# A change to a kernel

A Trainium2 kernel in raw Bass for eight cores. Each change is traced through the code before it is run; then its result is given, and at the end why.

## The inputs

From the reference program:

~~~python
D_MODEL = 2048
BATCH = 2
SEQ = 4096
DEPTH = 2
N_MIXERS = 2
EPS = 1e-6
D_FF = 5632
GM_WIDTH = D_MODEL
CHUNK = 128
GM_GROUPS = 16
GM_GROUP_DIM = GM_WIDTH // GM_GROUPS
CONV_WIDTH = D_MODEL
CONV_K = 31
N_SUB = 3
N_MOD = 3
N_A = (DEPTH + 1) // 2
N_B = DEPTH // 2
kernel_name = "macaron_gmlp_conformer_hybrid"
def setup_inputs(seed: int = 0) -> dict:
    key = jax.random.key(seed)
    ks = jax.random.split(key, 24)
    D, F, E, C, H, L = D_MODEL, D_FF, GM_WIDTH, CONV_WIDTH, GM_GROUPS, CHUNK
    nrm = lambda k, shape, s: (jax.random.normal(k, shape, jnp.float32) * s).astype(jnp.float32)
    x = nrm(ks[0], (BATCH, SEQ, D), 1.0)
    c = nrm(ks[1], (BATCH, D), 1.0)
    ada_w = nrm(ks[2], (DEPTH, D, N_SUB * N_MOD * D), 0.1 * D ** -0.5)
    ada_b = nrm(ks[3], (DEPTH, N_SUB, N_MOD, D), 0.02).at[:, :, 2].add(1.0).reshape(DEPTH, N_SUB * N_MOD * D)
    norm_g = 1.0 + nrm(ks[4], (DEPTH, N_SUB, D), 0.02)
    ffn_w_in = nrm(ks[5], (DEPTH, 2, D, 2 * F), D ** -0.5)
    ffn_w_out = nrm(ks[6], (DEPTH, 2, F, D), F ** -0.5)
    gm_w_in = nrm(ks[7], (N_A, D, 2 * E), D ** -0.5)
    gm_ln_g = 1.0 + nrm(ks[8], (N_A, E), 0.02)
    gm_ln_b = nrm(ks[9], (N_A, E), 0.02)
    gm_ws = nrm(ks[10], (N_A, H, L, L), L ** -0.5)
    gm_bs = 1.0 + nrm(ks[11], (N_A, H, L), 0.02)
    gm_w_out = nrm(ks[12], (N_A, E, D), E ** -0.5)
    cv_w_in = nrm(ks[13], (N_B, D, 2 * C), D ** -0.5)
    cv_b_in = nrm(ks[14], (N_B, 2 * C), 0.02)
    cv_dw_w = nrm(ks[15], (N_B, CONV_K, C), CONV_K ** -0.5)
    cv_dw_b = nrm(ks[16], (N_B, C), 0.02)
    cv_ln_g = 1.0 + nrm(ks[17], (N_B, C), 0.02)
    cv_ln_b = nrm(ks[18], (N_B, C), 0.02)
    cv_w_out = nrm(ks[19], (N_B, C, D), C ** -0.5)
    cv_b_out = nrm(ks[20], (N_B, D), 0.02)
    final_g = 1.0 + nrm(ks[21], (D,), 0.02)
    return {"x": x, "c": c, "ada_w": ada_w, "ada_b": ada_b, "norm_g": norm_g,
            "ffn_w_in": ffn_w_in, "ffn_w_out": ffn_w_out,
            "gm_w_in": gm_w_in, "gm_ln_g": gm_ln_g, "gm_ln_b": gm_ln_b,
            "gm_ws": gm_ws, "gm_bs": gm_bs, "gm_w_out": gm_w_out,
            "cv_w_in": cv_w_in, "cv_b_in": cv_b_in, "cv_dw_w": cv_dw_w, "cv_dw_b": cv_dw_b,
            "cv_ln_g": cv_ln_g, "cv_ln_b": cv_ln_b, "cv_w_out": cv_w_out, "cv_b_out": cv_b_out,
            "final_g": final_g}
~~~

## The kernel

This version passes the check below. Parts that the changes do not touch are left out, as marked.

~~~python
import numpy as np
import concourse.bass as bass
import concourse.mybir as mybir
from concourse.bass_utils import run_bass_kernel_spmd
F32 = mybir.dt.float32
BF16 = mybir.dt.bfloat16
AF = mybir.ActivationFunctionType
ALU = mybir.AluOpType
D = 2048
FF = 5632
T = 1056
TV = 1054
TM = 1024
HALO = 30
NT = 3
TN = 352
NCORE = 8
EPS = 1e-6
KC = 16
NS = 6
PIECE = 4096
ACOL = 512
NADA = 3
GROUPS = [(0, 8), (8, 8), (16, 8), (24, 6), (30, 6), (36, 8)]
SUBS = [(0, 0), (0, 1), (0, 2), (1, 0), (1, 1), (1, 2)]
ADA_US = 2.6
ADA_BG_US = 3.4
CBS = [4, 5, 6, 7, 0, 1, 2, 3, 8, 9, 10, 11]
TWIN = 2
NCW = 5
UP = [2 * TN // 4, TN // 4]
N_PRO = 8 * KC
N_ADA = 6 * 12 * KC
LENT = 12
NB_V = 3
ADA_LAT = 7.0
SM = {}
# ... lines 38 to 42 left out
NSM = _o
def ada_order():
    out = []
    for (l, s) in SUBS:
        for cb in CBS:
            for kc in range(KC):
                out.append((l, s, cb, kc))
    return out
def piece_cols(spec):
    return GROUPS[spec[3]][1] * 512 if spec[0] == "fout" else 64 * 36 if spec[0] == "dw" else PIECE
def pack_piece(spec, inp):
    k = spec[0]
    def two_block(W, ca, cb_):
        a = W[:, ca:ca + 128].reshape(16, 128, 128)
        b = W[:, cb_:cb_ + 128].reshape(16, 128, 128)
        return np.concatenate([a, b], axis=2).transpose(1, 0, 2).reshape(128, PIECE)
    def rows_cols(W, r0, n, c0):
        blk = W[r0:r0 + n * 128, c0:c0 + 512].reshape(n, 128, 512)
        return blk.transpose(1, 0, 2).reshape(128, n * 512)
    if k == "fin":
        _, l, f, fc = spec
        return two_block(inp["ffn_w_in"][l, f], fc * 128, FF + fc * 128)
    if k == "fout":
        _, l, f, g, dq = spec
# ... lines 67 to 69 left out
        _, nt, kh = spec
        return rows_cols(inp["gm_w_in"][0], kh * 1024, 8, 2048 + nt * 512)
    if k == "gu":
        _, ep = spec
        return two_block(inp["gm_w_in"][0], ep * 256, ep * 256 + 128)
    if k == "go":
        _, g, dq = spec
        return rows_cols(inp["gm_w_out"][0], g * 1024, 8, dq * 512)
    if k == "ci":
        _, cc = spec
# ... lines 80 to 91 left out
        _, g, dq = spec
        return rows_cols(inp["cv_w_out"][0], g * 1024, 8, dq * 512)
    raise ValueError(spec)
class Order:
# ... lines 96 to 146 left out
    def emit(self, *step):
        self.steps.append(step)
    def count(self, name, by=1):
        self.counts[name] = self.counts.get(name, 0) + by
        return self.counts[name]
    def bank(self, b):
        k = self.uses[b]
        self.uses[b] += 1
        return b, k
    def zpair(self):
        i = self.kz % 2 * 2
        self.kz += 1
        return self.bank(i), self.bank(i + 1)
    def zone(self):
        self.kz1 += 1
        return self.bank((self.kz1 - 1) % 4)
    def ynext(self):
        self.ky += 1
        return self.bank(4 + (self.ky - 1) % 3)
    def tnext(self):
        i = self.kt % 3
        self.kt += 1
        return i, self.tf_gone[i]
    def once(self, *key):
        new = key not in self.seen
        self.seen.add(key)
        return new
    def pump(self):
        while self.piece_next < min(len(PIECES), self.piece_limit) and self.piece_next - NS < self.released:
            j = self.piece_next
            self.emit("piece", j, self.piece_gone.get(j - NS), self.gate)
            self.piece_next += 1
    def acquire(self, spec):
        i = self.piece_acq
        assert PIECES[i] == spec, (i, PIECES[i], spec)
        assert i < self.piece_next, "weights out of step at piece %d" % i
        self.piece_acq += 1
        return i
    def piece_wait(self, i):
        return ("ring%d" % (i % NS), 16 * (i // NS + 1)) if self.once("piece", i) else None
    def release(self, i, tok):
        self.piece_gone[i] = tok
        while self.released in self.piece_gone:
            self.released += 1
        self.pump()
# ... lines 192 to 223 left out
    def flush_late(self, force=None):
        for it in self.late:
            it[0] -= 1
        while self.late and (force is not None or self.late[0][0] <= 0):
            b, l, s, cb = self.late.pop(0)[1]
            y = self.ynext()
            n = self.count("mod") if cb // 4 == 1 or (cb // 4 == 2 and (l, s) != (0, 1)) else None
            self.emit("ada_out", b, l, s, cb, y)
            self.mod_at[l * 3 + s, cb] = (b, ("mod", n) if n else ("free%d" % y[0], y[1] + 1))
            self.block_at[b] = ("free%d" % y[0], y[1] + 1)
            self.ada_done_at = (l, s, CBS.index(cb))
    def ada_chain(self):
        while self.ada_use < N_ADA:
            l, s, cb, _ = self.ada_seq[self.ada_use]
            yield from self.ada_block(l, s, cb)
    def ada_step(self):
        g = self.ada_gen
        if g is None:
            return False
        self.ada_gen = None
        ok = next(g, "end") != "end"
        self.ada_gen = g if ok else None
        return ok
    def ada_until(self, done):
        while not done():
            if not self.ada_step():
                break
            if self.late and not done():
                self.flush_late(0)
        if not done():
            self.flush_late(0)
    def ada_done(self, l, s, k):
        return (l, s, k) <= self.ada_done_at
    def ada_ready(self, nidx):
        if nidx < 6:
            self.ada_until(lambda: self.ada_done(nidx // 3, nidx % 3, 7))
    def bg_step(self):
        while self.bgq:
            if next(self.bgq[0], "end") == "end":
                self.bgq.pop(0)
                continue
            return True
        return False
    def bg_drain(self):
        while self.bg_step():
            pass
    def tick(self, us, rate=1.0):
        if self.bgq:
            self.bgc += us * rate
            while self.bgq and self.bgc >= 1.0:
                self.bgc -= 1.0
                self.bg_step()
        else:
            self.bgc = 0.0
        self.now += us
        self.ada_credit = min(3.0, self.ada_credit + us / (ADA_BG_US if self.bgq else ADA_US))
        n = 0
        while self.ada_credit >= 1.0 and n < 3:
            late = self.ada_t.get(self.ada_use, 0.0) + ADA_LAT > self.now
            if self.ada_done(0, 0, 11) and (self.ada_hold or late):
                break
            self.ada_credit -= 1.0
            n += 1
            if not self.ada_step():
                self.ada_credit = 0.0
    def flush_pe(self, keep=0):
        while len(self.deferred) > keep:
            self.emit(*self.deferred.pop(0))
    def mod_wait(self, on, at):
        return at[1] if self.once(on, at) else None
    def stat(self, kc, ti):
        n = self.nsq
        self.nsq += 1
        self.emit("square", n, kc, ti, self.x_at.get((kc, ti)))
        self.deferred.append(("stat", n, kc, ti, self.nst))
    def root(self, ti):
        self.emit("root", ti, self.nsq, self.nst + 1)
        self.nst += 1
    def recip(self, ti):
        self.nrs += 1
        self.rs_at[ti] = self.nrs
        self.emit("recip", ti, self.nst, self.nrs)
    def norm_mul(self, idx, ti, kc, eng="pool"):
        n = self.nbuf_n
        self.nbuf_n += 1
        self.nmul[eng] += 1
        self.emit("norm_mul", eng, ti, kc, n, self.rs_at[ti])
        return (eng, self.nmul[eng], n)
    def norm_aff(self, idx, ti, kc, mul):
        eng, m, n = mul
        self.nh += 1
        assert self.nh == n + 1
        self.emit("norm_aff", idx, ti, kc, n, eng, m, self.mod_wait("act", max(self.mod_at[idx, kc // 4], self.mod_at[idx, 4 + kc // 4])))
        if idx == 4:
            on = "pool" if kc % 2 == 0 else "dve"
            self.count("x_bias_" + on)
            self.emit("x_bias", on, ti, kc, self.nh, self.mod_at[idx, 8 + kc // 4][1])
        self.h_at[idx, ti] = self.nh
    def norm_gen(self, idx, ti, on_kc=None, pre=False):
# ... lines 323 to 347 left out
    def final_gen(self, ti):
        self.root(ti)
        self.recip(ti)
        yield
        for kc in range(KC):
            self.emit("final", ti, kc, self.rs_at[ti])
            if kc % 4 == 3:
                self.emit("store", ti, kc // 4)
            yield
    def need_h(self, ti, what):
        while self.hstate[ti] != what:
            if not self.bg_step():
                assert self.hstate[ti] == what, (ti, what, self.hstate)
    def h_wait(self, idx, ti):
        return ("h", self.h_at[idx, ti]) if self.once("h", idx, ti) else None
    def mm16(self, idx, i, half, ti, bank):
        self.need_h(ti, idx)
        self.emit("mm16", bank, i, half, ti, self.piece_wait(i), self.h_wait(idx, ti))
        self.flush_late()
    def x_update(self, idx, dc, ti, bank):
        self.emit("x_update", idx, dc, ti, bank, self.mod_wait("dve", self.mod_at[idx, 8 + dc // 4]),
                  self.reloads[ti, dc // 4] if (ti, dc // 4) in self.reloads and self.once("x", idx, dc // 4, ti) else None)
        self.x_at[dc, ti] = ("free%d" % bank[0], bank[1] + 1)
    def out_unit(self, idx, i, n, dc, ti, chunks):
        bank = self.ynext()
        last = max(self.ab_at[c, ti] for c in chunks)
        self.emit("out", bank, i, n, dc, ti, chunks, self.piece_wait(i), last[1] if self.once("ab", last) else None)
        self.x_update(idx, dc, ti, bank)
        self.flush_late()
        return ("full%d" % bank[0], bank[1] + 1)
    def out_group(self, idx, spec_of, n, chunks):
        for dq in range(4):
            i = self.acquire(spec_of(dq))
            for d_ in range(4):
                for ti in range(NT):
                    tok = self.out_unit(idx, i, n, 4 * dq + d_, ti, chunks)
                    self.tick(n * 0.149, 0.0)
            self.release(i, tok)
    def next_norm(self, ti, start_norm):
        self.flush_pe(0)
        self.bg_drain()
        self.bgq.append(start_norm(ti))
        self.bg_step()
# ... lines 391 to 393 left out
        for ti in range(NT):
# ... lines 395 to 403 left out
    def enter_sub(self):
        self.flush_pe(0)
        if self.pend is not None:
            self.bg_drain()
            self.bgq.append(self.pend)
            self.pend = None
            self.bg_step()
    def ffn(self, l, s, on_next):
# ... lines 412 to 414 left out
        def in_unit(fc, ti, i, mid=None):
# ... lines 416 to 430 left out
        NFC = FF // 128
# ... lines 432 to 460 left out
                def pre(ti, mid):
                    for j in range(TWIN):
                        tok = in_unit(NFC - TWIN + j, ti, gin[j], mid=mid if j == 0 else None)
                        if ti == NT - 1:
                            self.release(gin[j], tok)
                self.out_tilewise(idx, spec_of, n, chunks, on_next, pre)
    def spill(self, ti, kc):
        if kc % 4 == 3:
            n = self.spills.get((ti, kc // 4), 0) + 16
            self.spills[ti, kc // 4] = n
            self.emit("spill", ti, kc // 4, self.nh, self.counts.get("x_bias_pool", 0), self.counts.get("x_bias_dve", 0))
    def reload(self, ti, q, *after):
        n = self.reloads.get((ti, q), (None, 0))[1] + 16
        self.reloads[ti, q] = ("reload%d_%d" % (ti, q), n)
        self.emit("reload", ti, q, self.spills[ti, q], after)
    def gm_kc(self, ti, kc):
        if ti < 2:
            self.spill(ti, kc)
        if ti == 1 and kc == 1:
            self.emit("wv3", self.h_at[1, 0])
        if ti == 1 and kc == KC - 1:
            self.emit("gbs")
    def cv_kc(self, ti, kc):
        self.spill(ti, kc)
    def gmlp(self, l, on_next):
        idx = l * 3 + 1
        got = [self.acquire(("gv", nt, kh)) for nt in range(3) for kh in range(2)]
        NCH = 9
# ... lines 489 to 513 left out
        def v_act(c, nt, z):
            self.emit("v_act", z, c, nt, self.count("bn"))
        def v_ln(c):
            j = c if c < NB_V else NB_V
            gone = vn_gone.get("b") if c >= NB_V or c == 0 else None
            self.emit("v_ln", c, self.counts["bn"], gone)
            for q in range(4):
                spq.append((q, c))
        def spatial():
            q, c = spq.pop(0)
            y = self.ynext()
            self.emit("spatial", y, q, c, qc_at if self.once("qc") else None)
            if q == 3 and (c == 0 or c >= NB_V):
                vn_gone["b"] = ("full%d" % y[0], y[1] + 1)
            self.sp_at = ("free%d" % y[0], y[1] + 1)
# ... lines 529 to 585 left out
        def pre(ti, mid):
            for j in range(2):
                for half in range(2):
                    tok = u_unit(12 + 2 * j + half, half, ti, gin[j])
                    if mid is not None and j == 0 and half == 0:
                        mid()
                if ti == NT - 1:
                    self.release(gin[j], tok)
        self.out_tilewise(idx, lambda dq: ("go", 1, dq), 8, list(range(8, 16)), on_next, pre)
    def conv(self, l, on_next):
        idx = l * 3 + 1
        i = self.acquire(("dw",))
        self.emit("taps", self.piece_wait(i), self.x_at[KC - 1, NT - 1])
        self.release(i, ("taps", 1))
        group_gone = {}
        y_made = {}
        yq_gone = {}
        acc_at = {}
        csq_gone = {}
        ngroup = [0]
        def build(n):
            for g in range(4):
                m = ngroup[0]
                self.emit("cw", m, group_gone.get(m - NCW))
                ngroup[0] += 1
        def y_back(n):
            self.emit("y_back", n, yq_gone.get(n - 2 if n < KC else max(n - 3, KC - 1)))
            self.emit("y_ends", n)
        def conv_mm(n):
            p = n // KC
            halves = [(0, 1), (2, 3)] if p == 0 else [(0, 1, 2, 3)]
            for groups in halves:
                y = self.ynext()
                self.emit("conv_mm", y, n, groups)
                for g in groups:
                    group_gone[4 * n + g] = ("full%d" % y[0], y[1] + 1)
                yq_gone[n] = ("full%d" % y[0], y[1] + 1)
                m = self.count("conv")
                before = self.counts.get("acc", 0)
                self.emit("conv_out", y, n, groups, m, self.spills[2 * p, n % KC // 4], csq_gone.get(m - 2), before)
                acc_at[p] = csq_gone[m] = self.count("acc", len(groups))
        def ln_gen(p):
            y1, y2 = self.ynext(), self.ynext()
            tb, gone = self.tnext()
            self.emit("ln_stat", p, y1, y2, tb, gone, acc_at[p])
            self.tf_gone[tb] = ("ln_root", p + 1)
            yield
            for cc in range(KC):
                self.emit("ln_out", p, cc)
                self.emit("h_out", KC * p + cc)
                if cc:
                    self.emit("h_back", p, cc - 1, in_over[p])
                if cc % 4 == 3:
                    for ti in ((0, 1) if p == 0 else (2,)):
                        self.reload(ti, cc // 4, ("ln_h", KC * p + cc + 1))
                yield
            self.emit("h_back", p, KC - 1, in_over[p])
            for ti in ((0, 1) if p == 0 else (2,)):
                self.hstate[ti] = "c"
        in_over = {}
        first = True
        build(0)
        for p, tl in enumerate(([0, 1], [2])):
            for cc in range(KC):
                n = KC * p + cc
                i = self.acquire(("ci", cc))
                for ti in tl:
                    lr = 0.85 if p == 0 else 0.21
                    za, zg = self.zpair()
                    self.mm16(idx, i, 0, ti, za)
                    if first:
# ... lines 657 to 668 left out
                    self.tick(2.4, lr)
                    in_over[p] = ("full%d" % zg[0], zg[1] + 1)
                self.emit("y_out", n, ("free%d" % za[0], za[1] + 1))
                self.release(i, in_over[p])
                behind = n - 1 if n <= KC else n - 2
                if behind >= 0 and n != KC + 1:
                    conv_mm(behind)
                    build(behind + 1)
                    self.tick(2.8 if n <= KC else 1.5, lr)
                if n == KC + 1:
                    self.bgq.append(ln_gen(0))
        y_back(2 * KC - 1)
        self.bg_drain()
        self.ada_until(lambda: self.ada_done(l, 1, 11))
        self.ada_ready(idx + 1)
        conv_mm(2 * KC - 2)
        build(2 * KC - 1)
        got = [self.acquire(("co", g, dq)) for dq in range(3) for g in range(2)]
        got += [None, None]
        for ti in range(NT):
            for dc in range(KC):
# ... lines 690 to 701 left out
                    self.ada_hold = ti == NT - 1
                self.stat(dc, ti)
                self.flush_pe(2)
                if ti == 0 and dc == 3:
                    conv_mm(2 * KC - 1)
                    self.emit("co_extra", yq_gone[2 * KC - 1])
                    self.bgq.append(ln_gen(1))
                self.tick(2.4, 0.85)
                if ti == NT - 1 and dc % 4 == 3 and dc < 12:
                    tok = ("full%d" % y[0], y[1] + 1)
# ... lines 712 to 783 left out
        self.emit("end")
    def done_blocks(self):
        return self.ada_done_at[2] + 1 if self.ada_done_at[0] >= 0 else 0
def piece_list():
    out = []
    for (l, s) in SUBS:
        f = s // 2
        if s != 1:
            nfc = 0
            for g, (f0, n) in enumerate(GROUPS):
                while nfc < min(FF // 128 - TWIN, f0 + 16):
                    out.append(("fin", l, f, nfc))
                    nfc += 1
                if g == len(GROUPS) - 1:
                    out += [("fin", l, f, FF // 128 - TWIN + j) for j in range(TWIN)]
                out += [("fout", l, f, g, dq) for dq in range(4)]
        elif l == 0:
            out += [("gv", nt, kh) for nt in range(3) for kh in range(2)]
            out += [("gu", ep) for ep in range(6)] + [("go", 0, dq) for dq in range(4)]
            out += [("gu", 6), ("gu", 7)] + [("go", 1, dq) for dq in range(4)]
        else:
            out += [("dw",)] + [("ci", cc) for cc in range(KC)] * 2
            out += [("co", g, dq) for dq in range(3) for g in range(2)]
    return out
PIECES = piece_list()
EXTRA = [("gv", 3, 0), ("gv", 3, 1), ("co", 0, 3), ("co", 1, 3)]
def unique_pieces():
    out = []
    for spec in PIECES + EXTRA:
        if spec not in out:
            out.append(spec)
    return out
def build_program():
# ... lines 817 to 820 left out
    xT_d = nc.dram_tensor("xT", [D, T], F32, kind="ExternalInput").ap()
    sm_d = nc.dram_tensor("smalls", [128, NSM], F32, kind="ExternalInput").ap()
    id_d = nc.dram_tensor("idmask", [128, 128], F32, kind="ExternalInput").ap()
    gws_d = nc.dram_tensor("gws", [128, 2048], F32, kind="ExternalInput").ap()
    gbs_d = nc.dram_tensor("gbs", [128, 2048], F32, kind="ExternalInput").ap()
    ada_d = nc.dram_tensor("adaw", [N_ADA, 128, ACOL], F32, kind="ExternalInput").ap()
    ws_d = nc.dram_tensor("wstream", [len(specs), 128, PIECE], F32, kind="ExternalInput").ap()
    cvc_d = nc.dram_tensor("cvconst", [128, 448], F32, kind="ExternalInput").ap()
    ysc_d = [nc.dram_tensor("yphase%d" % p, [KC, 4, 128, UP[p]], BF16).ap() for p in range(2)]
    hsc_d = [nc.dram_tensor("hphase%d" % p, [KC, 4, 128, UP[p]], BF16).ap() for p in range(2)]
    xsp_d = nc.dram_tensor("xspill", [NT, 128, KC * TN], F32).ap()
    out_d = nc.dram_tensor("outT", [D, T], F32, kind="ExternalOutput").ap()
    NB = 106416
    SB = nc.alloc_sbuf_tensor("SB", [128, NB], BF16)
    cur = [0]
    def carve(units, dt=BF16, at=None):
        if at is None:
            at = cur[0]
            cur[0] += (units + 15) // 16 * 16
            assert cur[0] <= NB, ("SBUF overflow", cur[0])
        ap = SB[:, at:at + units]
        if dt == F32:
            ap = ap.bitcast(F32)
        return ap
# ... lines 845 to 848 left out
    ring = [carve(PIECE) for _ in range(NS)]
    AB0 = cur[0]
    AB = carve(16 * T).rearrange("p (c t) -> p c t", c=16)
# ... lines 852 to 858 left out
    tf = [carve(TN * 2, F32) for _ in range(3)]
    nbuf = [carve(TN * 2, F32) for _ in range(2)]
    sq = [carve(TN) for _ in range(3)]
    maskb = carve(128)
    ones1 = carve(128)
    onesD = carve(128)
    oneb = carve(16)
    epsc = carve(16, F32)
    condf = carve(32, F32)
    lnst = carve(176, F32)
    cv_at = [AB0]
    def cv_carve(units, dt=BF16):
        at = cv_at[0]
        cv_at[0] += (units + 15) // 16 * 16
        assert cv_at[0] <= AB0 + 16 * T
        return carve(units, dt, at=at)
    cw = [cv_carve(9 * 128).rearrange("p (d m) -> p d m", d=9) for _ in range(NCW)]
    ybuf = cv_carve(2 * TN)
    yq_b = cv_carve(8 * (UP[0] + 8))
    yq0 = [yq_b[:, 4 * k * (UP[0] + 8):4 * (k + 1) * (UP[0] + 8)].rearrange("p (g u) -> p g u", g=4) for k in range(2)]
    yq1 = [yq_b[:, 4 * k * (UP[1] + 8):4 * (k + 1) * (UP[1] + 8)].rearrange("p (g u) -> p g u", g=4) for k in range(3)]
    ytail = cv_carve(64 * 8).rearrange("p (g u) -> p g u", g=64)
    hq = [cv_carve(2 * TN) for _ in range(2)]
    acc1 = [cv_carve(4 * UP[p], F32).rearrange("p (g u) -> p g u", g=2) for p in range(2)]
    acc2 = [cv_carve(4 * UP[p], F32).rearrange("p (g u) -> p g u", g=2) for p in range(2)]
    csq = [cv_carve(2 * TN, F32) for _ in range(2)]
    cvec = cv_carve(384, F32)
    samec = cv_carve(128)
    samep = cv_carve(256, F32)
    dww = cv_carve(64 * 36).rearrange("p (g d m) -> p g d m", g=64, d=9)
    for i in range(16):
        ada_buf["pada%d" % i] = carve(ACOL * 2, F32, at=AB0 + i * T)
    wv3 = xb[:, :, 0:512]
    wsTm = xb[:, :, 512:640]
# ... lines 893 to 899 left out
    bank = [nc.alloc_psum_tensor("bank%d" % i, [128, 512], F32) for i in range(8)]
    stb = bank[7]
    def sm(name, a, b):
        o = SM[name]
        return smalls[:, o + a:o + b]
    def modv(idx, what):
        o = 288 if what == "BG" else idx * 48 + {"shift": 0, "scale": 16, "gate": 32, "A": 16, "HG": 32}[what]
        return mods[:, o:o + 16]
    xv = xT_d.rearrange("(c p) t -> p c t", p=128)
    outv = out_d.rearrange("(c p) t -> p c t", p=128)
    xspv = [xsp_d[ti].rearrange("p (c t) -> p c t", c=KC) for ti in range(NT)]
    def yq(n):
        return yq0[n % 2] if n < KC else yq1[n % 3]
    def phases(rows, p):
        return rows.rearrange("p (g u) -> p g u", g=4)[:, :, 0:UP[p]]
    def pass_cols(p):
        return slice(0, 2 * TN) if p == 0 else slice(2 * TN, T)
    def v_home(c):
        if c < NB_V:
            return vt_a[c], vn_a[c], 29 * c
        return vt_b, vn_b, 0
# ... lines 921 to 928 left out
    names += ["const", "cond",
# ... lines 930 to 932 left out
              "norm_pool", "norm_dve", "h",
              "x_bias_pool", "x_bias_dve",
              "bn", "ln_a", "ln_s", "ln_r", "ln_d", "vn", "ws", "u",
              "taps", "cv_zero", "cw", "y_ends", "cx", "acc",
              "ln_m", "ln_root", "ln_rstd", "ln_c", "ln_x", "ln_h", "final"]
    names += ["cvec", "samec", "samep"]
    names += ["y_out", "yq0", "yq1", "yq2", "h_out0", "h_out1", "hb0", "hb1"]
    from contextlib import ExitStack
    with ExitStack() as es:
        S = {n: es.enter_context(nc.semaphore("s_" + n)) for n in names}
        block = es.enter_context(nc.Block())
        def sem(at):
            return S[at[0]], at[1]
        def full(use):
            return S["full%d" % use[0]], use[1] + 1
        def free(use):
            return S["free%d" % use[0]], use[1] + 1
        def freed(use):
            return S["free%d" % use[0]], use[1]
        def yq_landed(n):
            k = n % 2 if n < KC else n % 3
            return S["yq%d" % k], 16 * sum((i % 2 if i < KC else i % 3) == k for i in range(n + 1))
        def tensor(e):
            for kind, *a in steps:
                if kind == "mm16":
# ... lines 958 to 1003 left out
                elif kind == "v_mm":
# ... lines 1005 to 1009 left out
                    for at in landed:
                        e.wait_ge(*sem(at))
                    for at in normed:
                        e.wait_ge(*sem(at))
                    for kc in range(KC):
                        if nt < 3:
# ... lines 1016 to 1039 left out
                elif kind == "conv_mm":
                    y, n, groups = a
                    u = UP[n // KC]
                    e.wait_ge(*freed(y))
                    if groups[0] == 0:
                        e.wait_ge(*yq_landed(n))
                        e.wait_ge(S["y_ends"], n + 1)
                        if n == 0:
                            e.wait_ge(S["cv_zero"], 1)
                    e.wait_ge(S["cw"], 4 * n + groups[-1] + 1)
                    for k, g in enumerate(groups):
                        for d in range(9):
# ... lines 1052 to 1054 left out
                elif kind == "ln_stat":
                    p, y1, y2, _, _, summed = a
                    u = UP[p]
                    e.wait_ge(S["acc"], summed)
                    e.wait_ge(S["samep"], 16)
                    e.wait_ge(*freed(y1))
# ... lines 1061 to 1067 left out
                elif kind == "co_mm":
# ... lines 1069 to 1071 left out
                    for at in landed:
                        e.wait_ge(*sem(at))
                    if normed:
                        e.wait_ge(*sem(normed))
# ... lines 1076 to 1080 left out
        def scalar(e):
            for kind, *a in steps:
# ... lines 1083 to 1115 left out
                elif kind == "glu":
                    za, zu, tb, gone, sl, ti = a
                    e.wait_ge(*full(za))
                    if gone:
                        e.wait_ge(*sem(gone))
                    e.activation(out=tf[tb], in_=bank[za[0]][:, 0:TN], func=AF.Silu).then_inc(free(za)[0], 1)
                elif kind == "v_act":
                    z, c, nt, _ = a
# ... lines 1124 to 1149 left out
                elif kind == "u":
                    z, tb, gone, _, _, _, _ = a
                    e.wait_ge(*full(z))
                    if gone:
                        e.wait_ge(*sem(gone))
                    e.activation(out=tf[tb], in_=bank[z[0]][:, 0:TN], func=AF.Gelu).then_inc(free(z)[0], 1)
                elif kind == "taps":
                    landed, _ = a
                    e.wait_ge(*sem(landed))
                    slot = int(landed[0][4:])
                    e.activation(out=dww.rearrange("p g d m -> p (g d m)"), in_=ring[slot][:, 0:64 * 36],
                                 func=AF.Copy).then_inc(S["taps"], 1)
                elif kind == "sigmoid":
                    zg, tb, gone, cc = a
# ... lines 1164 to 1169 left out
                elif kind == "conv_out":
# ... lines 1171 to 1180 left out
                    for k, g in enumerate(groups):
                        ins = e.activation(out=rows[:, g, :], in_=bank[y[0]][:, k * u:(k + 1) * u], func=AF.Identity,
                                           bias=cvec[:, 4 * cc + g:4 * cc + g + 1], scale=1.0)
                    ins.then_inc(S["cx"], 1)
                    if summed:
                        e.wait_ge(S["acc"], summed)
                    for k, g in enumerate(groups):
                        ins = e.activation(out=csq[m % 2][:, k * u:(k + 1) * u], in_=bank[y[0]][:, k * u:(k + 1) * u],
# ... lines 1189 to 1196 left out
                elif kind == "ln_out":
# ... lines 1198 to 1202 left out
                    if m > 1:
                        e.wait_ge(S["h_out%d" % (m % 2)], 16 * (m // 2))
                    for g in range(4):
                        ins = e.activation(out=made[:, g, :], in_=rows[:, g, :], func=AF.Silu,
                                           scale=cvec[:, 64 + 4 * cc + g:65 + 4 * cc + g],
                                           bias=cvec[:, 128 + 4 * cc + g:129 + 4 * cc + g])
                    ins.then_inc(S["ln_h"], 1)
        def vector(e):
            for kind, *a in steps:
# ... lines 1212 to 1356 left out
                elif kind == "taps":
                    e.memset(yq0[0][:, :, 0:8], 0.0)
                    e.memset(yq0[1][:, :, 0:8], 0.0)
                    for p in range(2):
                        e.memset(acc1[p], 0.0)
                        ins = e.memset(acc2[p], 0.0)
                    ins.then_inc(S["cv_zero"], 1)
                    e.wait_ge(S["taps"], 1)
                    e.wait_ge(S["samec"], 16)
                elif kind == "cw":
                    m, gone = a
                    if gone:
                        e.wait_ge(*sem(gone))
                    e.tensor_tensor(out=cw[m % NCW].rearrange("p d (c k) -> p d c k", k=4),
                                    in0=samec.rearrange("p (c k) -> p c k", k=4).unsqueeze(1).to_broadcast([128, 9, 32, 4]),
                                    in1=dww[:, m % 64].unsqueeze(2).to_broadcast([128, 9, 32, 4]),
                                    op=ALU.mult).then_inc(S["cw"], 1)
                elif kind == "y_in":
                    za, zg, tb, n, ti = a
                    cc = n % KC
                    u0 = 88 * ti if ti < 2 else 0
                    if ti != 1 and n:
                        e.wait_ge(S["y_out"], 16 * n)
                    e.wait_ge(*full(za))
                    e.wait_ge(*free(zg))
                    e.scalar_tensor_tensor(out=phases(ybuf[:, 0:4 * UP[n // KC]], n // KC)[:, :, u0:u0 + 88],
                                           in0=bank[za[0]][:, 0:TN].rearrange("p (u s) -> p s u", s=4),
                                           scalar=sm("cvbin", cc, cc + 1),
                                           in1=tf[tb].rearrange("p (s u) -> p s u", s=4), op0=ALU.add,
# ... lines 1386 to 1417 left out
                    e.scalar_tensor_tensor(out=xs[:, kc, ts_[ti]], in0=xs[:, kc, ts_[ti]], scalar=sm("fg", kc, kc + 1),
                                           in1=rstd[ti], op0=ALU.mult, op1=ALU.mult).then_inc(S["final"], 1)
        def gpsimd(e):
            for kind, *a in steps:
                if kind == "piece":
                    j, gone, ada_at = a
                    n = piece_cols(PIECES[j])
# ... lines 1425 to 1454 left out
                elif kind == "gws":
                    e.dma_start(out=wsTm, in_=gws_d.rearrange("p (h t) -> p h t", h=16)).then_inc(S["gws"], 16)
                elif kind == "taps":
                    _, over = a
                    e.wait_ge(*sem(over))
                    e.dma_start(out=samec, in_=cvc_d[:, 192:320]).then_inc(S["samec"], 16)
                    e.wait_ge(S["cv_zero"], 1)
                elif kind == "y_ends":
                    n, = a
                    p, cc = divmod(n, KC)
                    if p == 0:
                        e.wait_ge(*yq_landed(n))
                        e.tensor_copy(out=ytail[:, 4 * cc:4 * cc + 4, :],
                                      in_=yq(n)[:, :, UP[0]:UP[0] + 8]).then_inc(S["y_ends"], 1)
                    else:
                        e.wait_ge(*yq_landed(n))
                        e.wait_ge(S["y_ends"], KC)
                        e.tensor_copy(out=yq(n)[:, :, 0:8], in_=ytail[:, 4 * cc:4 * cc + 4, :]).then_inc(S["y_ends"], 1)
                elif kind == "conv_out":
                    y, n, groups, m, _, _, before = a
                    p, cc = divmod(n, KC)
                    u = UP[p]
                    rows = xs[:, cc, pass_cols(p)].rearrange("p (g u) -> p g u", g=4)
                    squares = csq[m % 2].rearrange("p (g u) -> p g u", u=u)
                    e.wait_ge(S["cx"], m)
                    for k in range(0, len(groups), 2):
                        if before + k:
                            e.wait_ge(S["acc"], before + k)
                        e.tensor_tensor(out=acc1[p], in0=acc1[p], in1=rows[:, groups[k]:groups[k] + 2, :],
                                        op=ALU.add).then_inc(S["acc"], 1)
                        if k == 0:
                            e.wait_ge(*free(y))
                        e.tensor_tensor(out=acc2[p], in0=acc2[p], in1=squares[:, k:k + 2, :],
                                        op=ALU.add).then_inc(S["acc"], 1)
                elif kind == "co_extra":
                    gone, = a
# ... lines 1491 to 1493 left out
        def sync(e):
            for kind, *a in steps:
# ... lines 1496 to 1506 left out
                elif kind == "taps":
                    _, over = a
                    e.wait_ge(*sem(over))
                    e.dma_start(out=cvec, in_=cvc_d[:, 0:192]).then_inc(S["cvec"], 16)
                    e.dma_start(out=samep, in_=cvc_d[:, 320:448]).then_inc(S["samep"], 16)
                elif kind == "y_out":
                    n, made = a
                    p, cc = divmod(n, KC)
                    e.wait_ge(*sem(made))
                    e.dma_start(out=ysc_d[p][cc].rearrange("g (c s) u -> (g c) (s u)", s=4),
                                in_=ybuf[:, 0:4 * UP[p]]).then_inc(S["y_out"], 16)
                elif kind == "y_back":
                    n, gone = a
                    p, cc = divmod(n, KC)
                    if gone:
                        e.wait_ge(*sem(gone))
                    if n > 1:
                        e.wait_ge(S["y_ends"], min(n - 1, KC))
                    e.wait_ge(S["y_out"], 16 * (n + 1))
                    e.dma_start(out=yq(n)[:, :, 8:8 + UP[p]],
                                in_=ysc_d[p][cc].rearrange("g q u -> q g u")).then_inc(yq_landed(n)[0], 16)
                elif kind == "h_out":
                    m, = a
                    p, cc = divmod(m, KC)
                    e.wait_ge(S["ln_h"], m + 1)
                    e.dma_start(out=hsc_d[p][cc].rearrange("g q u -> q g u"),
                                in_=hq[m % 2][:, 0:4 * UP[p]].rearrange("p (g u) -> p g u", g=4)
                                ).then_inc(S["h_out%d" % (m % 2)], 16)
                elif kind == "h_back":
                    p, cc, over = a
                    m = KC * p + cc
                    e.wait_ge(*sem(over))
                    e.wait_ge(S["h_out%d" % (m % 2)], 16 * (m // 2 + 1))
                    rows = hsc_d[p][cc].rearrange("g (c s) u -> (g c) s u", s=4)
                    for ti in ((0, 1) if p == 0 else (2,)):
# ... lines 1542 to 1555 left out
                elif kind == "reload":
                    ti, q, spilled, after = a
                    for at in after:
                        e.wait_ge(*sem(at))
                    e.wait_ge(S["spill%d_%d" % (ti, q)], spilled)
                    e.dma_start(out=xs[:, 4 * q:4 * q + 4, ts_[ti]],
                                in_=xspv[ti][:, 4 * q:4 * q + 4, :]).then_inc(S["reload%d_%d" % (ti, q)], 16)
                elif kind == "store":
                    ti, q = a
# ... lines 1565 to 1575 left out
def _pp(v, ncol):
    return np.ascontiguousarray(np.asarray(v, np.float32).reshape(ncol, 128).T)
# ... lines 1578 to 1583 left out
    order = ada_order()
# ... lines 1585 to 1592 left out
    of = np.arange(128)
# ... lines 1594 to 1599 left out
        def put(name, arr):
            sm_[:, SM[name]:SM[name] + arr.shape[1]] = arr
# ... lines 1602 to 1619 left out
_CACHE = {}
def run(inp, cores=NCORE, trace=False):
    if "p" not in _CACHE:
        _CACHE["p"] = build_program()
    nc, specs = _CACHE["p"]
    maps = make_in_maps(inp, specs)[:cores]
    res = run_bass_kernel_spmd(nc, maps, core_ids=list(range(cores)), trace=trace)
    outs = [np.ascontiguousarray(r["outT"].T) for r in res.results]
    return outs, res
def kernel(**inputs):
    inp = {k: np.asarray(v) for k, v in inputs.items()}
    outs, _ = run(inp)
    out = np.empty((2, 4096, D), np.float32)
    for k in range(NCORE):
        b, q = divmod(k, 4)
        lo = 0 if q == 0 else HALO
        n = min(TV, 4096 - q * TM)
        out[b, q * TM + lo:q * TM + n, :] = outs[k][lo:n]
    return out
~~~

## The check

Each version is built for the chip and then run in the instruction-level simulator with its race detector on. The run must end, and the outputs must be finite and agree with the reference within bounds. A version can fail by a data race, a semaphore race, a deadlock, NaN or inf, wrong values, a read of memory that it has not written, or a refusal by the build. The simulator fills memory that was never written with NaN and refuses most reads of bytes that still belong to an earlier tile.

## Change 1, to the kernel above

~~~diff
--- before.py
+++ after.py
@@ -598,8 +598,7 @@
         self.emit("taps", self.piece_wait(i), self.x_at[KC - 1, NT - 1])
         self.release(i, ("taps", 1))
         group_gone = {}
-        y_made = {}
-        yq_gone = {}
+        conv_at = {}
         acc_at = {}
         csq_gone = {}
         ngroup = [0]
@@ -609,8 +608,8 @@
                 self.emit("cw", m, group_gone.get(m - NCW))
                 ngroup[0] += 1
         def y_back(n):
-            self.emit("y_back", n, yq_gone.get(n - 2 if n < KC else max(n - 3, KC - 1)))
-            self.emit("y_ends", n)
+            over = n - 3 if n < KC else YQ_OVER.get(n, n - 5)
+            self.emit("y_back", n, conv_at.get(over))
         def conv_mm(n):
             p = n // KC
             halves = [(0, 1), (2, 3)] if p == 0 else [(0, 1, 2, 3)]
@@ -619,27 +618,31 @@
                 self.emit("conv_mm", y, n, groups)
                 for g in groups:
                     group_gone[4 * n + g] = ("full%d" % y[0], y[1] + 1)
-                yq_gone[n] = ("full%d" % y[0], y[1] + 1)
+                conv_at[n] = ("full%d" % y[0], y[1] + 1)
                 m = self.count("conv")
                 before = self.counts.get("acc", 0)
                 self.emit("conv_out", y, n, groups, m, self.spills[2 * p, n % KC // 4], csq_gone.get(m - 2), before)
                 acc_at[p] = csq_gone[m] = self.count("acc", len(groups))
+            if n < 2 * KC - 1:
+                build(n + 1)
         def ln_gen(p):
             y1, y2 = self.ynext(), self.ynext()
             tb, gone = self.tnext()
             self.emit("ln_stat", p, y1, y2, tb, gone, acc_at[p])
             self.tf_gone[tb] = ("ln_root", p + 1)
             yield
-            for cc in range(KC):
-                self.emit("ln_out", p, cc)
-                self.emit("h_out", KC * p + cc)
-                if cc:
-                    self.emit("h_back", p, cc - 1, in_over[p])
-                if cc % 4 == 3:
-                    for ti in ((0, 1) if p == 0 else (2,)):
-                        self.reload(ti, cc // 4, ("ln_h", KC * p + cc + 1))
-                yield
-            self.emit("h_back", p, KC - 1, in_over[p])
+            for cc in range(KC + 2):
+                if cc < KC:
+                    self.emit("ln_out", p, cc)
+                if cc > 1:
+                    self.emit("h_back", p, cc - 2, in_over[p])
+                if 1 <= cc <= KC:
+                    self.emit("h_out", KC * p + cc - 1)
+                    if cc % 4 == 0:
+                        for ti in ((0, 1) if p == 0 else (2,)):
+                            self.reload(ti, cc // 4 - 1, ("ln_h", KC * p + cc))
+                if cc < KC:
+                    yield
             for ti in ((0, 1) if p == 0 else (2,)):
                 self.hstate[ti] = "c"
         in_over = {}
@@ -650,7 +653,7 @@
                 n = KC * p + cc
                 i = self.acquire(("ci", cc))
                 for ti in tl:
-                    lr = 0.85 if p == 0 else 0.21
+                    lr = 0.85 if p == 0 else 0.22
                     za, zg = self.zpair()
                     self.mm16(idx, i, 0, ti, za)
                     if first:
@@ -670,19 +673,17 @@
                     in_over[p] = ("full%d" % zg[0], zg[1] + 1)
                 self.emit("y_out", n, ("free%d" % za[0], za[1] + 1))
                 self.release(i, in_over[p])
-                behind = n - 1 if n <= KC else n - 2
-                if behind >= 0 and n != KC + 1:
+                behind = n - 2 if n < KC + 2 else n - 3
+                if behind >= 0 and n != KC + 2:
                     conv_mm(behind)
-                    build(behind + 1)
-                    self.tick(2.8 if n <= KC else 1.5, lr)
-                if n == KC + 1:
+                    self.tick(2.8 if n < KC + 2 else 1.5, lr)
+                if n == KC + 2:
                     self.bgq.append(ln_gen(0))
         y_back(2 * KC - 1)
         self.bg_drain()
         self.ada_until(lambda: self.ada_done(l, 1, 11))
         self.ada_ready(idx + 1)
-        conv_mm(2 * KC - 2)
-        build(2 * KC - 1)
+        conv_mm(2 * KC - 3)
         got = [self.acquire(("co", g, dq)) for dq in range(3) for g in range(2)]
         got += [None, None]
         for ti in range(NT):
@@ -702,9 +703,11 @@
                     self.ada_hold = ti == NT - 1
                 self.stat(dc, ti)
                 self.flush_pe(2)
-                if ti == 0 and dc == 3:
+                if ti == 0 and dc == 1:
+                    conv_mm(2 * KC - 2)
+                if ti == 0 and dc == 4:
                     conv_mm(2 * KC - 1)
-                    self.emit("co_extra", yq_gone[2 * KC - 1])
+                    self.emit("co_extra", conv_at[2 * KC - 1])
                     self.bgq.append(ln_gen(1))
                 self.tick(2.4, 0.85)
                 if ti == NT - 1 and dc % 4 == 3 and dc < 12:
@@ -784,6 +787,7 @@
         self.emit("end")
     def done_blocks(self):
         return self.ada_done_at[2] + 1 if self.ada_done_at[0] >= 0 else 0
+YQ_OVER = {KC: KC - 3, KC + 1: KC - 2, KC + 2: KC - 2, KC + 3: KC - 1, KC + 4: KC - 1}
 def piece_list():
     out = []
     for (l, s) in SUBS:
@@ -860,6 +864,7 @@
     nbuf = [carve(TN * 2, F32) for _ in range(2)]
     sq = [carve(TN) for _ in range(3)]
     maskb = carve(128)
+    samec = carve(128)
     ones1 = carve(128)
     onesD = carve(128)
     oneb = carve(16)
@@ -873,17 +878,17 @@
         assert cv_at[0] <= AB0 + 16 * T
         return carve(units, dt, at=at)
     cw = [cv_carve(9 * 128).rearrange("p (d m) -> p d m", d=9) for _ in range(NCW)]
-    ybuf = cv_carve(2 * TN)
-    yq_b = cv_carve(8 * (UP[0] + 8))
-    yq0 = [yq_b[:, 4 * k * (UP[0] + 8):4 * (k + 1) * (UP[0] + 8)].rearrange("p (g u) -> p g u", g=4) for k in range(2)]
-    yq1 = [yq_b[:, 4 * k * (UP[1] + 8):4 * (k + 1) * (UP[1] + 8)].rearrange("p (g u) -> p g u", g=4) for k in range(3)]
-    ytail = cv_carve(64 * 8).rearrange("p (g u) -> p g u", g=64)
-    hq = [cv_carve(2 * TN) for _ in range(2)]
+    phase_b = cv_carve(4032)
+    def rows_at(at, u):
+        return phase_b[:, at:at + 4 * u].rearrange("p (g u) -> p g u", g=4)
+    ybuf = [rows_at(0, UP[0]), rows_at(4 * UP[0], UP[0])], [rows_at(0, UP[1]), rows_at(4 * UP[1], UP[1])]
+    yq0 = [rows_at(1408 + 736 * k, UP[0] + 8) for k in range(3)]
+    yq1 = [rows_at(at, UP[1] + 8) for at in (2144, 2528, 2912, 1408, 1776)]
+    hq = [phase_b[:, 704:1408], phase_b[:, 3328:4032]]
     acc1 = [cv_carve(4 * UP[p], F32).rearrange("p (g u) -> p g u", g=2) for p in range(2)]
     acc2 = [cv_carve(4 * UP[p], F32).rearrange("p (g u) -> p g u", g=2) for p in range(2)]
     csq = [cv_carve(2 * TN, F32) for _ in range(2)]
     cvec = cv_carve(384, F32)
-    samec = cv_carve(128)
     samep = cv_carve(256, F32)
     dww = cv_carve(64 * 36).rearrange("p (g d m) -> p g d m", g=64, d=9)
     for i in range(16):
@@ -909,7 +914,7 @@
     outv = out_d.rearrange("(c p) t -> p c t", p=128)
     xspv = [xsp_d[ti].rearrange("p (c t) -> p c t", c=KC) for ti in range(NT)]
     def yq(n):
-        return yq0[n % 2] if n < KC else yq1[n % 3]
+        return yq0[n % 3] if n < KC else yq1[(n - KC) % 5]
     def phases(rows, p):
         return rows.rearrange("p (g u) -> p g u", g=4)[:, :, 0:UP[p]]
     def pass_cols(p):
@@ -933,10 +938,10 @@
               "norm_pool", "norm_dve", "h",
               "x_bias_pool", "x_bias_dve",
               "bn", "ln_a", "ln_s", "ln_r", "ln_d", "vn", "ws", "u",
-              "taps", "cv_zero", "cw", "y_ends", "cx", "acc",
+              "taps", "cv_zero", "cw", "cx", "acc",
               "ln_m", "ln_root", "ln_rstd", "ln_c", "ln_x", "ln_h", "final"]
     names += ["cvec", "samec", "samep"]
-    names += ["y_out", "yq0", "yq1", "yq2", "h_out0", "h_out1", "hb0", "hb1"]
+    names += ["y_out0", "y_out1", "yq0", "yq1", "yq2", "yq3", "yq4", "h_out0", "h_out1", "hb0", "hb1"]
     from contextlib import ExitStack
     with ExitStack() as es:
         S = {n: es.enter_context(nc.semaphore("s_" + n)) for n in names}
@@ -950,8 +955,9 @@
         def freed(use):
             return S["free%d" % use[0]], use[1]
         def yq_landed(n):
-            k = n % 2 if n < KC else n % 3
-            return S["yq%d" % k], 16 * sum((i % 2 if i < KC else i % 3) == k for i in range(n + 1))
+            k = n % 3 if n < KC else n % 5
+            times = sum(i % 3 == k for i in range(min(n + 1, KC))) + 2 * sum(i % 5 == k for i in range(KC, n + 1))
+            return S["yq%d" % k], 16 * times
         def tensor(e):
             for kind, *a in steps:
                 if kind == "mm16":
@@ -1043,7 +1049,6 @@
                     e.wait_ge(*freed(y))
                     if groups[0] == 0:
                         e.wait_ge(*yq_landed(n))
-                        e.wait_ge(S["y_ends"], n + 1)
                         if n == 0:
                             e.wait_ge(S["cv_zero"], 1)
                     e.wait_ge(S["cw"], 4 * n + groups[-1] + 1)
@@ -1357,6 +1362,7 @@
                 elif kind == "taps":
                     e.memset(yq0[0][:, :, 0:8], 0.0)
                     e.memset(yq0[1][:, :, 0:8], 0.0)
+                    e.memset(yq0[2][:, :, 0:8], 0.0)
                     for p in range(2):
                         e.memset(acc1[p], 0.0)
                         ins = e.memset(acc2[p], 0.0)
@@ -1375,11 +1381,13 @@
                     za, zg, tb, n, ti = a
                     cc = n % KC
                     u0 = 88 * ti if ti < 2 else 0
-                    if ti != 1 and n:
-                        e.wait_ge(S["y_out"], 16 * n)
+                    if ti != 1 and n > 1:
+                        e.wait_ge(S["y_out%d" % (n % 2)], 16 * (n // 2))
+                    if n == KC:
+                        e.wait_ge(S["y_out1"], 16 * (n // 2))
                     e.wait_ge(*full(za))
                     e.wait_ge(*free(zg))
-                    e.scalar_tensor_tensor(out=phases(ybuf[:, 0:4 * UP[n // KC]], n // KC)[:, :, u0:u0 + 88],
+                    e.scalar_tensor_tensor(out=ybuf[n // KC][n % 2][:, :, u0:u0 + 88],
                                            in0=bank[za[0]][:, 0:TN].rearrange("p (u s) -> p s u", s=4),
                                            scalar=sm("cvbin", cc, cc + 1),
                                            in1=tf[tb].rearrange("p (s u) -> p s u", s=4), op0=ALU.add,
@@ -1418,6 +1426,7 @@
                     e.scalar_tensor_tensor(out=xs[:, kc, ts_[ti]], in0=xs[:, kc, ts_[ti]], scalar=sm("fg", kc, kc + 1),
                                            in1=rstd[ti], op0=ALU.mult, op1=ALU.mult).then_inc(S["final"], 1)
         def gpsimd(e):
+            e.dma_start(out=samec, in_=cvc_d[:, 192:320]).then_inc(S["samec"], 16)
             for kind, *a in steps:
                 if kind == "piece":
                     j, gone, ada_at = a
@@ -1455,21 +1464,7 @@
                 elif kind == "gws":
                     e.dma_start(out=wsTm, in_=gws_d.rearrange("p (h t) -> p h t", h=16)).then_inc(S["gws"], 16)
                 elif kind == "taps":
-                    _, over = a
-                    e.wait_ge(*sem(over))
-                    e.dma_start(out=samec, in_=cvc_d[:, 192:320]).then_inc(S["samec"], 16)
                     e.wait_ge(S["cv_zero"], 1)
-                elif kind == "y_ends":
-                    n, = a
-                    p, cc = divmod(n, KC)
-                    if p == 0:
-                        e.wait_ge(*yq_landed(n))
-                        e.tensor_copy(out=ytail[:, 4 * cc:4 * cc + 4, :],
-                                      in_=yq(n)[:, :, UP[0]:UP[0] + 8]).then_inc(S["y_ends"], 1)
-                    else:
-                        e.wait_ge(*yq_landed(n))
-                        e.wait_ge(S["y_ends"], KC)
-                        e.tensor_copy(out=yq(n)[:, :, 0:8], in_=ytail[:, 4 * cc:4 * cc + 4, :]).then_inc(S["y_ends"], 1)
                 elif kind == "conv_out":
                     y, n, groups, m, _, _, before = a
                     p, cc = divmod(n, KC)
@@ -1513,16 +1508,18 @@
                     n, made = a
                     p, cc = divmod(n, KC)
                     e.wait_ge(*sem(made))
-                    e.dma_start(out=ysc_d[p][cc].rearrange("g (c s) u -> (g c) (s u)", s=4),
-                                in_=ybuf[:, 0:4 * UP[p]]).then_inc(S["y_out"], 16)
+                    e.dma_start(out=ysc_d[p][cc].rearrange("g (c s) u -> (g c) s u", s=4),
+                                in_=ybuf[p][n % 2]).then_inc(S["y_out%d" % (n % 2)], 16)
                 elif kind == "y_back":
                     n, gone = a
                     p, cc = divmod(n, KC)
                     if gone:
                         e.wait_ge(*sem(gone))
-                    if n > 1:
-                        e.wait_ge(S["y_ends"], min(n - 1, KC))
-                    e.wait_ge(S["y_out"], 16 * (n + 1))
+                    if p:
+                        e.dma_start(out=yq(n)[:, :, 0:8],
+                                    in_=ysc_d[0][cc][:, :, UP[0] - 8:UP[0]].rearrange("g q u -> q g u")
+                                    ).then_inc(yq_landed(n)[0], 16)
+                    e.wait_ge(S["y_out%d" % (n % 2)], 16 * (n // 2 + 1))
                     e.dma_start(out=yq(n)[:, :, 8:8 + UP[p]],
                                 in_=ysc_d[p][cc].rearrange("g q u -> q g u")).then_inc(yq_landed(n)[0], 16)
                 elif kind == "h_out":
~~~

### Trace

1. The hunks, in order.
   - `conv`: `y_made` and `yq_gone` go; `conv_at` comes in. `y_back` takes `over` from n-3, `YQ_OVER` or n-5, and no longer emits `y_ends`.
   - `conv_mm`: records `conv_at` and calls `build(n + 1)` itself.
   - `ln_gen`: `h_out` is one step later, `h_back` two; `reload` moves to `cc % 4 == 0`.
   - Main loop: convolution lags by 2, then by 3 from n = 19; nothing at n = 18; `ln_gen(0)` at n = 18. Convolutions 29, 30 and 31 come after the loop.
   - `YQ_OVER` added.
   - SBUF: `samec` moves out of AB. One `phase_b` of 4032 units now holds `ybuf`, `yq0` (3), `yq1` (5) and `hq` (2); `ytail` goes.
   - `yq`: `n % 3`, then `(n - KC) % 5`.
   - Semaphores: `y_ends` goes, `y_out` splits in two, `yq3` and `yq4` are added, `yq_landed` is recounted.
   - Tensor drops the `y_ends` wait. Vector clears `yq0[2]` and has new `y_in` waits. GpSimd loads `samec` first and drops the tail copies.
   - Sync: `y_out` writes from the new `ybuf`; `y_back` in phase 1 issues a second DMA that brings the 8-column tail from `ysc_d[0]`.

2. `conv_at` and `build`. `y_back(n)` for n < 16 needs convolution n-3. The loop emits convolution n-2 at trip n, so convolution n-3 is recorded by trip n-1. `build(n + 1)` needs `group_gone.get(m - 5)`: for m = 7 that is group 2 of convolution 0, recorded just above in the same call. For m = 4 the lookup is -1, so no wait is needed for a fresh slot. The guard `n < 2 * KC - 1` stops it after 31. This closes.

3. `ln_gen`. cc = 0 emits `ln_out` 0; cc = 1 emits `ln_out` 1 and `h_out` 0; cc = 2 emits `h_back` 0 and `h_out` 1; cc = 17 emits `h_back` 15. `h_back` m waits `h_out` at `16 * (m // 2 + 1)`, and that DMA is earlier on the sync queue. Scalar's `ln_out` m waits `16 * (m // 2)`, satisfied by m-2. `reload` at cc = 4, 8, 12, 16 covers quarters 0 to 3 and waits `ln_h` at KC*p + cc, which is the last row of that quarter. No cycle appears.

4. Double `ybuf`. For n = 2, `y_in` waits `y_out0` at 16, which is `y_out` 0. For n = 16 it waits `y_out0` at 128 (n = 14) and `y_out1` at 128 (n = 15). That covers both old halves, and 17 in `ybuf[1][1]` (352 to 704) lies inside the buffer of n = 14, already covered. `y_back` n waits `16 * (n // 2 + 1)`, and at most one DMA is outstanding per semaphore, since `y_in` n+2 waited for it. Closed by those two lines.

5. `yq_landed`. n = 16 has k = 1: phase 0 gave n = 1, 4, 7, 10, 13, five times, plus 2, so 112. Could an earlier and a later DMA on `yq1` mix? n = 16 waits for convolution 13, which had itself waited for 80. n = 20 uses k = 0 and waits for convolution 15, the last phase 0 user of that semaphore. n = 21 waits for 16. The two phase 1 DMAs of one n are both counted before any reader passes. The counts hold.

6. The tail DMA reads `ysc_d[0][cc]` columns 168 to 176, the same columns as the old `ytail` copy (`UP[0]:UP[0] + 8` of a buffer shifted by 8). `y_back(cc)` earlier on the sync queue waited for that `y_out`. The source is ready, and the zero columns of all three `yq0` slots are covered by `cv_zero`, with the first convolution waiting for it and later tensor work behind it.

7. `phase_b` addresses. `UP` is [176, 88].
   - `ybuf[0]`: 0-704 and 704-1408. `ybuf[1]`: 0-352 and 352-704.
   - `yq0`: 4 × 184 = 736 each, so 1408-2144, 2144-2880, 2880-3616.
   - `yq1`: `rows_at(at, UP[1] + 8)` is 4 × 96 = 384 units each. With `at in (2144, 2528, 2912, 1408, 1776)`: slot 0 is 2144-2528, slot 1 2528-2912, slot 2 2912-3296, slot 3 1408-1792, slot 4 1776-2160.
   - `hq`: 704-1408 and 3328-4032.
   
   Slots 3 and 4 share 1776-1792, and slots 4 and 0 share 2144-2160. The step from 1408 to 1776 is 368, while a slot takes 384.

8. Are the shared bytes really used? Slot 3's offsets 368 to 384 are group 3, columns 80 to 96, inside the `8:8 + UP[p]` that the main DMA of n = 19 writes. Slot 4's offsets 0 to 16 are group 0, columns 0 to 16: the tail DMA of n = 20 writes 0 to 8 and the main DMA writes 8 to 16. So the DMAs of n = 19 and n = 20 both land on these 32 bytes per partition. The matmul windows are in left-out lines, but the two DMA writes are printed and suffice.

9. Does anything order n = 19 against n = 20? `YQ_OVER` gives `KC + 3: KC - 1` and `KC + 4: KC - 1`, so both wait only for convolution 15. `y_back(20)` also waits `y_out0` at 176, which follows from `y_in` 20. Neither depends on `yq_landed(19)`. The only printed wait on that landing is convolution 19, emitted at trip 22 (behind = 19). The sync queue only issues in order. The Trainium skill's DMA page says that two DMAs through the same engine are not ordered in their writes and that only the completion semaphore orders them.

10. Could another path order them? The calls to `y_back` inside the loop are in left-out lines of `conv`. The indirect path would be vector: before trip 22's convolution, `build(19)` makes groups 76 to 79, whose waits reach groups 71 to 74, meaning convolutions 17 and 18, never 19. So `y_in` up to 22, and the `y_out` DMAs behind it, give no order on convolution 19. The write of n = 20 also has no order against convolution 19's use of slot 3.

11. The second overlap. `y_back(21)` uses slot 0 and `over = n - 5` = 16. Its tail DMA writes 2144-2160 while slot 4 still holds n = 20, group 3's last columns, and convolution 20 is not waited for. The pattern returns at 24/25/26 and 29/30/31. Even on a lucky schedule, the first columns of group 0 or the last of group 3 would hold another channel block's data.

12. Remaining places. `yq1` over `yq0`: n = 16 (2144-2528) needs 13; n = 17 and 18 reach slot 2, need 14; 19 and 20 need 15. These are covered by `YQ_OVER`, and in-order matmuls cover the smaller numbers. `hq[1]` at 3328 overlies old `yq0[2]`, dead after convolution 14, and `ln_stat` waits for phase 0's sums. `hq[0]` overlies `ybuf[0][1]`, drained by n = 15. `samec` costs 128 units; the total is partly in left-out lines, and `cv_carve` shrinks.

13. Weighing. Queue orders, counts and space show nothing against the change. The overlap of `yq1` slots 3/4 and 4/0 is fixed by arithmetic, and the reuse waits are written for disjoint slots. The conflicting DMA writes have no ordering chain, so the race detector is expected to stop at n = 19 and 20 before any comparison of values. Wrong values rank second.

Verdict before the run: it fails with a data race (chance of passing: 3 in 100).

### Result

The version failed with a data race.

~~~text
RaceCondition: Single-core race (core 0)
WRITE(SB) without proper synchronization with prior op WRITE(SB) that updates s_yq4 to 32, but this WRITE only waited on s_yq4 >= 0. Both are SDMA packets (numbered per (queue, engine) ring, over the whole run, in the order their producers registered them): prior is packets on HWDGE queue of SP (qSPDynamicHW) engines 0,1,2,3,4,5,6,7,8,9,10,11,12,13,14,15 (#1231 on engine 0); current is packets on HWDGE queue of SP (qSPDynamicHW) engines 0,1,2,3,4,5,6,7,8,9,10,11,12,13,14,15 (#1234 on engine 0): same ring (engine 0), but no packet from #1231 up to (not including) #1234 carries DMB or WB, and a  [cut]
Prior Instruction I-53911 :  SP DMACopy out=[dt.bfloat16@SB_set+82440:[[106416, 128], [96, 4], [1, 88]]] in=[dt.bfloat16@yphase1_set+135168:[[88, 128], [11264, 4], [1, 88]]] queue=qSPDynamicHW mode=Copy oob_is_err=True cce_op=AluOpType.bypass single_packet=False ant_dge_precooked=True  update:S[s_yq4]+=16
Current Instruction I-53917 :  SP DMACopy out=[dt.bfloat16@SB_set+82800:[[106416, 128], [96, 4], [1, 8]]] in=[dt.bfloat16@yphase0_set+360616:[[176, 128], [22528, 4], [1, 8]]] queue=qSPDynamicHW mode=Copy oob_is_err=True cce_op=AluOpType.bypass single_packet=False ant_dge_precooked=True  update:S[s_yq0]+=16
~~~

## Trying a fix

Steps 7 to 9 found it. `s_yq4` to 32 is n = 19's main DMA (82440, slot 3), and the current write, I-53917, is n = 20's tail (82800, slot 4). Slot 3's last row ends at 82816. Step 11's slot 4/0 overlap needs the same cure: disjoint 384-unit slots.

~~~diff
--- before.py
+++ after.py
@@ -884,5 +884,5 @@
     ybuf = [rows_at(0, UP[0]), rows_at(4 * UP[0], UP[0])], [rows_at(0, UP[1]), rows_at(4 * UP[1], UP[1])]
     yq0 = [rows_at(1408 + 736 * k, UP[0] + 8) for k in range(3)]
-    yq1 = [rows_at(at, UP[1] + 8) for at in (2144, 2528, 2912, 1408, 1776)]
+    yq1 = [rows_at(at, UP[1] + 8) for at in (2176, 2560, 2944, 1408, 1792)]
     hq = [phase_b[:, 704:1408], phase_b[:, 3328:4032]]
     acc1 = [cv_carve(4 * UP[p], F32).rearrange("p (g u) -> p g u", g=2) for p in range(2)]
~~~

Five slots of 384 fill 1408 to 3328 exactly, between `hq[0]` and `hq[1]`, so no space total changes. Against `yq0`, n = 16 still needs convolution 13, n = 17 and 18 need 14, n = 19 and 20 need 15, as `YQ_OVER` says; later reuse waits for n - 5. The remaining risk is a second fault in the lagged convolutions, the later `h_back` order or left-out lines that the early stop hid. That risk looks small. Chance of passing: 90 in 100.

The patched version failed with a data race.

~~~text
RaceCondition: Single-core race (core 0)
WRITE(SB) without proper synchronization with prior op WRITE(SB) that updates s_co31 to 16, but this WRITE only waited on s_co31 >= 0. The prior op is SDMA packets on SWDGE queue 0 (qPoolDynamic) engines 0,1,2,3,4,5,6,7,8,9,10,11,12,13,14,15 (#270 on engine 0).
Prior Instruction I-51134 :  PL DMACopy out=[dt.bfloat16@SB_set+79360:[[106416, 128], [1, 4096]]] in=[dt.float32@wstream_set+167772160:[[4096, 128], [1, 4096]]] queue=qPoolDynamic mode=Copy oob_is_err=True cce_op=AluOpType.bypass single_packet=False ant_dge_precooked=False  update:S[s_co31]+=16
Current Instruction I-39179 : ACT Activation out=[dt.bfloat16@SB_set+81728:[[106416, 128], [1, 88]]] in=[dt.float32@SB_set+704:[[53208, 128], [1, 88]], dt.float32@SB_set+44416:[[53208, 128], [1, 1]], dt.float32@SB_set+44352:[[53208, 128], [1, 1]], 0] func=ActivationFunctionType.Silu 
~~~

### A second try, on top of the first

The first fault is gone; another that it hid shows. `s_co31` belongs to the prior write, the `co_extra` load of 4096 units at 79360, which ends at 83456. `phase_b` starts at 81024, so its first 2432 units are overwritten. The current write at 81728 is `ln_out` into `hq[0]`, offset 704. `co_extra` waits only for convolution 31, and `ln_gen(1)` follows. The old `hq` started at 84 x 100 + 48 = 8448 units into AB, above the load's end at 8192; the change moved it down to 6464. A repair must keep both `hq` slots above 2432 without meeting live `yq1` slots. Offsets 704 to 2624 hold the five `yq1` slots, 2624 and 3328 the `hq`. n = 18 then reaches `yq0[0]` at 1408, so it must wait for convolution 15.

~~~diff
--- before.py
+++ after.py
@@ -788,5 +788,5 @@
     def done_blocks(self):
         return self.ada_done_at[2] + 1 if self.ada_done_at[0] >= 0 else 0
-YQ_OVER = {KC: KC - 3, KC + 1: KC - 2, KC + 2: KC - 2, KC + 3: KC - 1, KC + 4: KC - 1}
+YQ_OVER = {KC: KC - 3, KC + 1: KC - 2, KC + 2: KC - 1, KC + 3: KC - 1, KC + 4: KC - 1}
 def piece_list():
     out = []
@@ -884,6 +884,6 @@
     ybuf = [rows_at(0, UP[0]), rows_at(4 * UP[0], UP[0])], [rows_at(0, UP[1]), rows_at(4 * UP[1], UP[1])]
     yq0 = [rows_at(1408 + 736 * k, UP[0] + 8) for k in range(3)]
-    yq1 = [rows_at(at, UP[1] + 8) for at in (2176, 2560, 2944, 1408, 1792)]
-    hq = [phase_b[:, 704:1408], phase_b[:, 3328:4032]]
+    yq1 = [rows_at(at, UP[1] + 8) for at in (2240, 704, 1088, 1472, 1856)]
+    hq = [phase_b[:, 2624:3328], phase_b[:, 3328:4032]]
     acc1 = [cv_carve(4 * UP[p], F32).rearrange("p (g u) -> p g u", g=2) for p in range(2)]
     acc2 = [cv_carve(4 * UP[p], F32).rearrange("p (g u) -> p g u", g=2) for p in range(2)]
~~~

Both `hq` slots clear the load. What it covers is used up by convolution 31. n = 16 stays inside `yq0[1]`; n = 17 and 18 overlie `ybuf[0][1]`, whose last `y_out` the sync queue already awaited in `y_back(15)`. `hq[0]` overlies `yq0` slots that are dead before `ln_stat`. The longer wait of n = 18 forms no printed cycle. The other `co_extra` load's place is left out, likely below this one, and a further hidden fault is possible. Chance of passing: 87 in 100.

The patched version passed the check.

The run confirms that the disjoint slots and the higher `hq` end both races; it was not made on a chip, and it did not test the `YQ_OVER` hunk alone. The patch cures both faults, and n = 18 gives up one convolution of lead. "must keep both `hq` slots above 2432" is too strong: shifting `phase_b` also serves. That `co_extra` waits "only" for convolution 31, and the place of `y_back(15)`, guess at left-out lines.

## Why change 1 failed

Two rules decide the case. Rotating slots need a step of at least their full length, or reuse waits that cover the neighbour as well. Before the change `yq1` was cut by `4 * k * (UP[1] + 8)`, which keeps its slots disjoint by construction. The Trainium skill's DMA page says that two DMAs on one queue are not ordered in their writes, so issue order on sync did not help.

The second fault is one of place against time. A load that borrows a region by address may cover only buffers whose present contents are no longer in use when it starts, and their next write has to come after what it loaded has been read. The `co_extra` load borrows the front of AB while `ln_gen(1)` is still to come. Before the change `cw`, `ybuf`, `yq_b` and `ytail` lay in front of `hq` and kept it clear of the load. The change packed one `hq` slot among the borrowed bytes.

A chip would be exposed to the first fault too (not run): n = 20 can also overwrite slot 3 before convolution 19 reads it.

The trace in hindsight. The forecast was right, by the true cause of the first race; steps 7 to 9 decided it. The trace missed the second fault: step 12 checks `hq[0]` against `ybuf[0][1]` and not against the `co_extra` load, whose address is in left-out lines. Step 13's "Queue orders, counts and space show nothing against the change" is therefore false of the space.

Step 11 is false twice. "Its tail DMA writes 2144-2160": the tail is 8 columns, 2144 to 2152; the main DMA writes 2152 to 2160. "Even on a lucky schedule": if `y_back(20)` runs after convolution 19 has read slot 3, that pair does no damage, and no printed line excludes this.

The slot 4 and slot 0 overlap, which neither message names, is absent from the patched version: 1856 + 384 = 2240. Step 10 rested partly on left-out lines of `conv`, where `y_back` is called. Step 1's "`h_back` two" holds only when counted from `ln_out`: against the old code, `h_back` of a row moves one step later, from step m + 1 to step m + 2.

To carry over. When hand-written offsets pack rotating slots into one region, compare each start plus the full slot length, padding columns included, with the next start. Where they overlap, check whether the reuse waits cover the neighbour slot as well as the same slot. When buffers move inside a region, also check every load that borrows that region by address against the buffers that are in use when it starts, and against those that are written again with no wait until what it loaded has been read.
